# A change to a kernel

A Trainium2 kernel in raw Bass. Each change is traced through the code before it is run; then its result is given, and at the end why.

## The inputs

From the reference program:

~~~python
D_MODEL = 1024
BATCH = 1
SEQ = 256
DEPTH = 2
D_FF = 2816
NORM_EPS = 1e-6
N_BRANCH = 4
GDN_HEADS = 4
GDN_DK = 64
GDN_DV = 64
GDN_CONV = 4
GDN_CHUNK = 64
S5_GROUPS = 16
S5_GROUP_WIDTH = 16
S5_STATE = 64
S5_WIDTH = S5_GROUPS * S5_GROUP_WIDTH
LRU_WIDTH = 256
LRU_BLOCKS = 4
LRU_BLOCK_WIDTH = LRU_WIDTH // LRU_BLOCKS
LRU_CONV = 4
LRU_C = 8.0
RET_HEADS = 4
RET_DK = 64
RET_DV = 64
RET_CHUNK = 128
ROPE_BASE = 10000.0
BRANCH_WIDTH = 256
IN_SPLITS = (
    GDN_HEADS * (2 * GDN_DK + GDN_DV),
    GDN_HEADS * GDN_DV,
    GDN_HEADS,
    GDN_HEADS,
    S5_WIDTH,
    LRU_WIDTH,
    LRU_WIDTH,
    RET_HEADS * RET_DK,
    RET_HEADS * RET_DK,
    RET_HEADS * RET_DV,
    RET_HEADS * RET_DV,
    N_BRANCH * D_MODEL,
)
N_IN = sum(IN_SPLITS)
kernel_name = "hybrid_gdn_s5_rglru_retnet_macaron"
F32 = jnp.float32
~~~

The reference program's inputs, by name, type and shape:

~~~text
x: float32 [1, 256, 1024]
positions: int32 [1, 256]
ffn1_norm: float32 [2, 1024]
ffn1_w_gate: float32 [2, 1024, 2816]
ffn1_w_up: float32 [2, 1024, 2816]
ffn1_w_down: float32 [2, 2816, 1024]
mix_norm: float32 [2, 1024]
w_in: float32 [2, 1024, 6920]
gdn_conv_w: float32 [2, 4, 768]
gdn_a_log: float32 [2, 4]
gdn_dt_bias: float32 [2, 4]
gdn_norm_w: float32 [2, 64]
s5_lambda_re: float32 [2, 16, 64]
s5_lambda_im: float32 [2, 16, 64]
s5_b_re: float32 [2, 16, 64, 16]
s5_b_im: float32 [2, 16, 64, 16]
s5_c_re: float32 [2, 16, 16, 64]
s5_c_im: float32 [2, 16, 16, 64]
s5_d: float32 [2, 16, 16]
s5_log_dt: float32 [2, 16]
s5_w_glu: float32 [2, 256, 256]
s5_b_glu: float32 [2, 256]
lru_conv_w: float32 [2, 4, 256]
lru_conv_b: float32 [2, 256]
lru_w_a: float32 [2, 4, 64, 64]
lru_b_a: float32 [2, 256]
lru_w_i: float32 [2, 4, 64, 64]
lru_b_i: float32 [2, 256]
lru_lambda: float32 [2, 256]
ret_norm_w: float32 [2, 256]
w_branch: float32 [2, 4, 256, 1024]
w_out: float32 [2, 1024, 1024]
ffn2_norm: float32 [2, 1024]
ffn2_w_gate: float32 [2, 1024, 2816]
ffn2_w_up: float32 [2, 1024, 2816]
ffn2_w_down: float32 [2, 2816, 1024]
final_norm: float32 [1024]
~~~

## The kernel

This version passes the check below. Parts that the changes do not touch are left out, as marked.

~~~python
import math
import numpy as np
import concourse.bass as bass
from concourse import mybir
from contextlib import ExitStack
F32 = mybir.dt.float32
F32R = mybir.dt.float32r
ALU = mybir.AluOpType
ACT = mybir.ActivationFunctionType
P = 128
SEQ, DM, DFF, DEPTH = 256, 1024, 2816, 2
KD = DM // P
# ... lines 13 to 19 stand in the diff
SLOTS = 4
SLOT = 1024
LEVELS = 6
# ... lines 23 to 26 left out
PI_C = [float(np.float32(x)) for x in (6.28125, 0.0019350051879882812, 3.0199159819567e-07)]
# ... lines 28 to 31 left out
for _name, _n in [("n1", 8), ("nm", 8), ("n2", 8), ("gconv", 24), ("dtb", 1), ("alog", 1), ("gnorm", 1),
# ... lines 33 to 35 left out
    PCOLS[_name] = (_at, _at + _n)
    _at += _n
NPAR = _at
# ... lines 39 to 46 stand in the diff
EARLY = CCOLS["bo"][0]
PROJ = ["ba", "qkv0", "qkv1", "qkv2", "lx", "ly", "su", "z", "rq", "rk", "rg", "rv"]
SLAB = 53152
# ... lines 50 to 82 left out
for _i, (_name, _, _) in enumerate(PIECES):
    UNIT_PIECES.setdefault(_name.split(".")[0], []).append(_i)
UNIT_ORDER = list(UNIT_PIECES)
PIECE_AT = {}
_at = 0
for _name, _n, _ in PIECES:
# ... lines 89 to 99 left out
LEVEL_UNITS = [()] + [("xt", "ty")] * (LEVELS - 2) + [("ty",)]
SIDE = ([("lr", "act"), ("li", "act"), ("l2q", "act"), ("l2k", "act"), ("rowt", "act"), ("eb", "act"),
         ("ktr", "dve"), ("vtr", "dve")]
        + [(n, "dve") for n in ("gb0", "gb1", "kk0", "bb0", "kk1", "bb1", "qk0", "qk1")]
        + [u for lv in range(LEVELS) for u in
           ([(f"t0_{lv}", "act"), (f"t1_{lv}", "act")]
            + [(f"{n}{hp}_{lv}", "dve") for hp in range(2) for n in LEVEL_UNITS[lv]]
            + [(f"pq{s}", "dve") for s in ([2 * lv, 2 * lv + 1] if lv < 4 else [])]
            + ([("rotq", "dve"), ("rotk", "dve")] if lv == 4 else []))]
        + [("u", "act"), ("w", "act"),
           ("su0", "dve"), ("sc0", "dve"), ("sc1", "dve"),
           ("ws1", "dve"), ("oi1", "act"), ("su1", "dve"), ("sc2", "dve"), ("sc3", "dve"),
           ("ws2", "dve"), ("oi2", "act"), ("su2", "dve"), ("ro", "act"),
           ("ws3", "dve"), ("oi3", "act"), ("glu", "act"), ("rm", "dve"),
           ("oa0", "dve"), ("oa1", "dve"), ("rv2", "act"), ("gs", "act")])
class Units:
    def __init__(self, order, banks):
        self.order, self.banks = order, banks
        self.index = {name: i for i, (name, _) in enumerate(order)}
    def bank(self, name):
        return self.banks[self.index[name] % len(self.banks)]
    def ready(self, name):
        return self.index[name] + 1
# ... lines 123 to 125 left out
    def taken(self, name):
        i = self.index[name]
        return sum(1 for _, e in self.order[:i + 1] if e == self.order[i][1])
def trunk(nc, weights, params, consts, positions, x_in, y_out):
    ctx = ExitStack()
    with ctx:
# ... lines 132 to 134 left out
        def sb(name, cols, dt=F32, over=None, skip=0):
            if over is None:
# ... lines 137 to 139 left out
            else:
                place[name] = place[over] + skip
# ... lines 142 to 147 stand in the diff
        whi, wlo = sb("whi", SLOTS * SLOT, F32R), sb("wlo", SLOTS * SLOT, F32R)
        cst = sb("cst", NCST)
        par = sb("par", NPAR)
        wide = sb("wide", 32 * SEQ)[:].rearrange("p (k t) -> p k t", k=32)
        hh = two("hh", MF, dt=F32R, over="wide")
# ... lines 153 to 157 left out
        qkv = two("qkv", 6)
# ... lines 159 to 162 left out
        flat8 = two("flat8", 8)
        brh = sb("brh", 8 * SEQ, F32R, over="flat8")[:].rearrange("p (n k t) -> p n k t", n=NB, k=2)
# ... lines 165 to 178 stand in the diff
        brl = [two("brl0", dt=F32R, over="qkv"), two("brl1", dt=F32R, over="qkv", skip=2 * SEQ),
# ... lines 180 to 191 stand in the diff
        ybank = psum[7]
        once = {n: nc.alloc_semaphore(n) for n in ("small_loads", "x_load", "tables_load", "pre_dve", "remainders", "pre_act", "pre_pool", "fin_dve", "fin_act",
                                                   "fin_pe", "stored")}
        per_layer = {}
        def S(name):
            if name not in per_layer:
                per_layer[name] = nc.alloc_semaphore(name)
            return per_layer[name]
        def par_(name, a=0, b=None):
            lo, hi = PCOLS[name]
            return par[:, lo + a:(lo + b if b is not None else hi)]
# ... lines 203 to 210 stand in the diff
        ones = cst_("one").to_broadcast([P, P])
        sm = {}
        for i, n in enumerate(["dt", "lrdt", "th", "mag", "n1", "r1", "r2", "sn", "cs", "ai", "nr", "den", "cre",
# ... lines 214 to 217 left out
        one_col = cst_("one")
# ... lines 219 to 257 left out
                link(nc.vector.tensor_scalar(ang, ang, cst_("freq"), None, ALU.mult))
# ... lines 259 to 273 left out
        with nc.Fori(0, DEPTH) as layer:
            with nc.Block() as block:
                @block.sync
                def _(sp):
                    layer_params = params[bass.ds(layer, 1), :, :].rearrange("a p n -> (a p) n")
                    sp.dma_start(par[:, 0:NORMS], layer_params[:, 0:NORMS]).then_inc(S("norms"), 16)
                    for i, (name, n, _) in enumerate(PIECES):
                        if i >= RAW_SLOTS:
                            sp.wait_ge(*low_ready(i - RAW_SLOTS))
                        at = PIECE_AT[name]
# ... lines 284 to 288 left out
                def _(pe):
                    mm = nc.tensor.matmul
# ... lines 291 to 303 left out
                    def side_bank(name):
                        if side.previous(name):
                            who = side.previous(name)
                            pe.wait_ge(S(f"side_{who[1]}"), side.taken(who[0]))
                        return side.bank(name)
# ... lines 309 to 387 left out
                    pe.wait_ge(S("rows"), 1)
# ... lines 389 to 411 left out
                    for unit, q0 in (("ktr", 2), ("vtr", 4)):
                        ps = side_bank(unit)
                        for j in range(2):
                            for t in range(2):
                                last = nc.tensor.transpose(ps[:, j * 256 + t * P:j * 256 + (t + 1) * P], qkv[:, q0 + t, j * P:(j + 1) * P], ident)
# ... lines 417 to 434 stand in the diff
                    gate(1)
                    against_k("kk0", 2, 0)
# ... lines 437 to 443 left out
                    def s5_in(s):
# ... lines 445 to 447 left out
                        mm(ps[:, SEQ:512], par_("sbi", c, c + P)[r], su[r, s // 4, :], start=True, stop=True).then_inc(S("side"), 1)
                    def s5_out(s):
# ... lines 450 to 454 left out
                        mm(o, par_("sci", s * 32, s * 32 + 32), xs[:, 1, :], start=False, stop=True, tile_position=(0, q)).then_inc(S("s5y"), 1)
                    pe.wait_ge(S("main_act"), main.taken("su"))
                    for lv in range(LEVELS):
                        for hp in range(2):
                            if lv == 0:
                                pe.wait_ge(S("y_first"), hp + 1)
                            else:
                                pe.wait_ge(S("lowc"), 2 * lv + hp + 1)
                            if lv == 1:
                                pe.wait_ge(S("side_act"), side.taken(f"t{hp}_0"))
                            if lv > 1:
                                pe.wait_ge(S("side_dve"), side.taken(f"xt{hp}_{lv - 1}"))
# ... lines 467 to 476 stand in the diff
                            if lv:
                                pe.wait_ge(S("side_act"), side.taken(f"t{hp}_{lv}"))
                            if lv > 1:
                                pe.wait_ge(S("side_dve"), side.taken(f"ty{hp}_{lv - 1}"))
                            for n in LEVEL_UNITS[lv]:
                                ps = side_bank(f"{n}{hp}_{lv}")
# ... lines 483 to 489 stand in the diff
                            s5_in(2 * lv + 1)
                        if 0 < lv < 5:
                            s5_out(2 * lv - 2)
                            s5_out(2 * lv - 1)
                        if lv == 4:
                            pe.wait_ge(S("main_act"), main.taken("rv"))
                            for unit, src in (("rotq", rq), ("rotk", rk)):
                                ps = side_bank(unit)
                                for t in range(2):
                                    last = mm(ps[:, t * SEQ:(t + 1) * SEQ], cst_("perm"), src[:, t, :], start=True, stop=True)
                                last.then_inc(S("side"), 1)
                    gate(10)
                    pe.wait_ge(S("side_dve"), side.taken(f"ty1_{LEVELS - 1}"))
                    ps = side_bank("u")
                    for h in range(NH):
# ... lines 505 to 518 stand in the diff
                        if n == 0:
                            pe.wait_ge(S("side_act"), side.taken("u"))
                        else:
                            pe.wait_ge(S("side_dve"), side.taken(f"ws{n}"))
                        ps = side_bank(f"su{n}")
                        for t in range(2):
                            last = mm(ps[:, t * P:(t + 1) * P], kdec[r, j, t * P:(t + 1) * P], uu[r, j, t * P:(t + 1) * P], start=True, stop=True)
                        last.then_inc(S("side"), 1)
                    def from_state(n):
                        r0 = 64 * (n % 2)
                        c = slice(64 * n, 64 * n + 64)
                        pe.wait_ge(S("side_dve"), side.taken(f"su{n - 1}"))
                        pe.wait_ge(S("side_act"), side.taken("w"))
                        ps = side_bank(f"ws{n}")
                        for t in range(2):
                            last = mm(ps[r0:r0 + 64, t * P:(t + 1) * P], wT[:, t, c], state[:, t, :], start=True, stop=True)
                        last.then_inc(S("side"), 1)
                        ps = side_bank(f"oi{n}")
                        for t in range(2):
                            last = mm(ps[:, t * 64:(t + 1) * 64], state[:, t, :], qdec[:, t, c], start=True, stop=True)
                        last.then_inc(S("side"), 1)
                    def scores(h):
                        t, r = h // 2, slice(64 * (h % 2), 64 * (h % 2) + 64)
                        ps = side_bank(f"sc{h}")
                        mm(ps[:, 0:SEQ], rk[r, t, 0:P], rq[r, t, :], start=True, stop=True)
                        mm(ps[:, SEQ:384], rk[r, t, P:SEQ], rq[r, t, P:SEQ], start=True, stop=True).then_inc(S("side"), 1)
# ... lines 545 to 562 left out
                    pe.wait_ge(S("side_dve"), side.taken("sc3"))
# ... lines 564 to 573 left out
                    ps = side_bank("glu")
                    for o in range(2):
                        for k in range(2):
                            c = k * 256 + o * P
                            last = mm(ps[:, o * SEQ:(o + 1) * SEQ], par_("wglu", c, c + P), tmpE[:, k, :], start=(k == 0), stop=(k == 1))
                    last.then_inc(S("side"), 1)
                    pe.wait_ge(S("side_act"), side.taken("ro"))
                    means("rm", tmpB)
                    half("g13", 0)
                    pe.wait_ge(S("side_dve"), side.taken("ws3"))
                    for j in range(2):
# ... lines 585 to 591 stand in the diff
                    half("g13", 1)
                    pe.wait_ge(S("go_sq"), 1)
                    means("gs", tmpD)
# ... lines 595 to 614 left out
                def _(act):
# ... lines 616 to 647 left out
                    def rms(norm, which):
                        for j, unit in enumerate((f"ssq{norm}a", f"ssq{norm}b")):
                            act.wait_ge(S("main"), main.ready(unit))
# ... lines 651 to 655 left out
                    def silus(f, ms):
                        for m in ms:
                            ahead(f"gu{f}_{m}")
                            act.wait_ge(S("main"), main.ready(f"gu{f}_{m}"))
# ... lines 660 to 702 left out
                    for i in range(3):
                        ahead(f"qkv{i}")
                        act.wait_ge(S("main"), main.ready(f"qkv{i}"))
                        A(qkvp[:, 2 * i:2 * i + 2, 3:], halves(main.bank(f"qkv{i}")[:]), ACT.Identity).then_inc(S("main_act"), 1)
# ... lines 707 to 712 left out
                    def copied(unit, dst):
                        ahead(unit)
                        act.wait_ge(S("main"), main.ready(unit))
                        A(dst, halves(main.bank(unit)[:]), ACT.Identity).then_inc(S("main_act"), 1)
# ... lines 717 to 721 left out
                    A(qkvp[:, :, 3:], qkv, ACT.Tanh, scale=0.5).then_inc(S("conv_t"), 1)
# ... lines 723 to 726 left out
                    A(mx_sq[:, 0:2, :], qkv[:, 0:2, :], ACT.Square, scale=0.5).then_inc(S("qk_sq"), 1)
                    A(mx_sq[:, 2:4, :], qkv[:, 2:4, :], ACT.Square, scale=0.5).then_inc(S("qk_sq"), 1)
                    ahead("rq")
                    for unit, dst, hb in (("lr", tmpB, hba), ("li", tmpD, hbi)):
                        act.wait_ge(S("side"), side.ready(unit))
                        A(dst[:, 0, :], side.bank(unit)[:, 0:SEQ], ACT.Tanh, scale=0.5, bias=hb[:, 0:1])
                        A(dst[:, 1, :], side.bank(unit)[:, SEQ:512], ACT.Tanh, scale=0.5, bias=hb[:, 1:2]).then_inc(S("side_act"), 1)
# ... lines 734 to 741 left out
                    for unit, dst in (("l2q", mx_sq[:, 0:2, :]), ("l2k", mx_sq[:, 2:4, :])):
                        act.wait_ge(S("side"), side.ready(unit))
                        A(dst, halves(side.bank(unit)[:]), ACT.Sqrt, scale=float(DH), bias=eps_col).then_inc(S("side_act"), 1)
# ... lines 745 to 750 left out
                    act.wait_ge(S("side"), side.ready("rowt"))
                    A(rowT, halves(side.bank("rowt")[:, 0:SEQ]), ACT.Identity).then_inc(S("side_act"), 1)
                    copied("rv", rv)
                    def gate(i):
                        ahead(f"g{i}")
                        act.wait_ge(S("main"), main.ready(f"g{i}"))
# ... lines 757 to 760 left out
                        A(gates[:, 2 * i:2 * i + 2, :], halves(main.bank(f"g{i}")[:]), ACT.Tanh, scale=0.5).then_inc(S("main_act"), 1)
                    ahead("g0")
                    act.wait_ge(S("side"), side.ready("eb"))
                    A(egb, halves(side.bank("eb")[:]), ACT.Exp).then_inc(S("side_act"), 1)
# ... lines 765 to 768 left out
                    for hp in range(2):
                        act.wait_ge(S("side_dve"), side.taken(f"gb{hp}"))
                        A(flat(dec)[:, hp, :], flat(dec)[:, hp, :], ACT.Exp).then_inc(S("dec"), 1)
                    gate(1)
                    gate(2)
                    gate(3)
# ... lines 775 to 781 stand in the diff
                    A(tmpE, tmpE, ACT.Tanh, scale=GELU_C).then_inc(S("s5gt"), 1)
                    act.wait_ge(S("side"), side.ready("u"))
                    A(uu, halves(side.bank("u")[:]), ACT.Identity).then_inc(S("side_act"), 1)
                    act.wait_ge(S("side"), side.ready("w"))
                    A(wT, halves(side.bank("w")[:]), ACT.Identity).then_inc(S("side_act"), 1)
                    gate(11)
                    def inter(n):
                        act.wait_ge(S("side"), side.ready(f"oi{n}"))
                        A(go[:, :, 64 * n:64 * n + 64], halves(side.bank(f"oi{n}")[:, 0:P]), ACT.Identity).then_inc(S("side_act"), 1)
                    inter(1)
# ... lines 792 to 795 left out
                    act.wait_ge(S("side"), side.ready("ro"))
                    A(tmpB, halves(side.bank("ro")[:]), ACT.Identity).then_inc(S("side_act"), 1)
# ... lines 798 to 800 left out
                    act.wait_ge(S("side"), side.ready("glu"))
                    A(tmpF[:, 0, :], side.bank("glu")[:, 0:SEQ], ACT.Tanh, scale=0.25, bias=hbg[:, 0:1])
                    A(tmpF[:, 1, :], side.bank("glu")[:, SEQ:512], ACT.Tanh, scale=0.25, bias=hbg[:, 1:2]).then_inc(S("side_act"), 1)
                    act.wait_ge(S("side_dve"), side.taken("rm"))
                    A(tmpC, tmpB, ACT.Square).then_inc(S("ro_sq"), 1)
                    act.wait_ge(S("side_dve"), side.taken("oa1"))
                    A(tmpD, go, ACT.Square).then_inc(S("go_sq"), 1)
                    act.wait_ge(S("side"), side.ready("rv2"))
                    A(tmpC, halves(side.bank("rv2")[:]), ACT.Sqrt, bias=eps_col).then_inc(S("side_act"), 1)
# ... lines 810 to 813 left out
                    act.wait_ge(S("side"), side.ready("gs"))
                    A(tmpD, halves(side.bank("gs")[:]), ACT.Sqrt, bias=eps_col).then_inc(S("side_act"), 1)
# ... lines 816 to 826 left out
                def _(pool):
                    tt = nc.gpsimd.tensor_tensor
                    def low_parts(names):
                        for i in [i for i in BY_POOL if PIECES[i][0].split(".")[0] in names]:
                            pool.wait_ge(S("high"), i + 1)
                            tt(slot(wlo, i), slot(raw, i), r32(slot(whi, i)), ALU.subtract).then_inc(S("low_pool"), 1)
                    def low_inputs(which):
                        for k in range(1, KD, 2):
                            pool.wait_ge(S("xh"), which * KD + k + 1)
                            tt(xl[:, k, :], flat8[:, k, :], r32(xh[:, k, :]), ALU.subtract).then_inc(S("normed_pool"), 1)
                    def low_branch(n, src):
                        pool.wait_ge(S("branch_high"), {2: 1, 1: 2}[n])
                        tt(brl[n], src, r32(brh[:, n]), ALU.subtract).then_inc(S(f"branch{n}"), 1)
                    def level_blocks(lv):
                        for hp in range(2):
                            if lv == 0:
                                pool.wait_ge(S("side_dve"), side.taken(f"qk{hp}"))
                            elif lv == 1:
                                pool.wait_ge(S("y_first"), hp + 1)
# ... lines 846 to 852 stand in the diff
                        if s >= 1:
                            pool.wait_ge(S("s5x"), s)
                        if s >= 2:
                            pool.wait_ge(S("s5y"), s - 1)
                        tt(xs, ss, over(cosE[:, s, :], 2), ALU.mult)
                        tt(s5n, ss, over(sinE[:, s, :], 2), ALU.mult).then_inc(S("pool"), 1)
                        pool.wait_ge(S("pool"), s + 1)
                        tt(xs[:, 0, :], xs[:, 0, :], s5n[:, 1, :], ALU.subtract)
                        tt(xs[:, 1, :], xs[:, 1, :], s5n[:, 0, :], ALU.add).then_inc(S("s5x"), 1)
# ... lines 862 to 879 left out
                    tt(ta, tb, ta, ALU.subtract).then_inc(S("turns"), 1)
# ... lines 881 to 884 left out
                    tt(tb, tb, ta, ALU.subtract).then_inc(S("turns"), 1)
                    low_inputs(1)
                    low_parts(PROJ + [f"g{i}" for i in range(4)])
                    pool.wait_ge(once["tables_load"], 16)
# ... lines 889 to 895 stand in the diff
                            level_blocks(lv + 1)
                        if lv + 2 == LEVELS:
                            pool.wait_ge(S("lowc"), 2 * LEVELS)
                            nc.gpsimd.memset(state, 0.0).then_inc(S("state_zero"), 1)
# ... lines 900 to 903 left out
                    pool.wait_ge(S("side_dve"), side.taken("su2"))
# ... lines 905 to 910 left out
                def _(dve):
# ... lines 912 to 918 left out
                    def split_to(n):
                        for i in [i for i in BY_DVE if split[0] <= i < n]:
                            dve.wait_ge(S("high"), i + 1)
                            V.tensor_tensor(slot(wlo, i), slot(raw, i), r32(slot(whi, i)), ALU.subtract).then_inc(S("low_dve"), 1)
# ... lines 923 to 925 left out
                    def low_input(which, k):
                        if k % 2 == 0:
                            dve.wait_ge(S("xh"), which * KD + k + 1)
                            V.tensor_tensor(xl[:, k, :], flat8[:, k, :], r32(xh[:, k, :]), ALU.subtract).then_inc(S("normed_dve"), 1)
                    def normed(norm, which, wname):
                        dve.wait_ge(S("main_act"), main.taken(f"ssq{norm}b"))
                        V.reciprocal(inv_rms, rms_col).then_inc(S("inv_rms"), 1)
                        dve.wait_ge(S("main"), main.ready(f"inv{norm}"))
# ... lines 934 to 940 left out
                    def low_hidden(f, m):
                        dve.wait_ge(S("hh"), MF * (f - 1) + m + 1)
                        V.tensor_tensor(hl[:, m, :], tmpC[:, m % 2, :], r32(hh[:, m, :]), ALU.subtract).then_inc(S("hidden"), 1)
# ... lines 944 to 955 left out
                    def down(units, scale):
                        for j, unit in enumerate(units):
                            ahead(unit)
                            dve.wait_ge(S("main"), main.ready(unit))
# ... lines 960 to 966 left out
                    one = cst_("one").to_broadcast([P, SEQ])
# ... lines 968 to 1045 left out
                        last = V.tensor_tensor_scan(tmpC[:, 0, c], cst_("one").to_broadcast([P, 64]), tmpC[:, 1, c], 0.0, ALU.mult, ALU.add)
# ... lines 1047 to 1057 left out
                    V.tensor_copy(rows[96:100, :], tmpF[96:100, 1, :]).then_inc(S("rows"), 1)
# ... lines 1059 to 1088 left out
                    V.scalar_tensor_tensor(qkv, qkvp[:, :, 3:], 1.0, qkv, ALU.add, ALU.mult).then_inc(S("silu_q"), 1)
# ... lines 1090 to 1092 left out
                    dve.wait_ge(S("side_act"), side.taken("li"))
# ... lines 1094 to 1113 left out
                    dve.wait_ge(S("side_act"), side.taken("l2k"))
# ... lines 1115 to 1118 left out
                    V.scalar_tensor_tensor(qkv[:, 2:4, :], qkv[:, 2:4, :], 0.5, mx_sq[:, 2:4, :], ALU.mult, ALU.mult).then_inc(S("k_normed"), 1)
# ... lines 1120 to 1124 left out
                    dve.wait_ge(S("side_act"), side.taken("eb"))
                    V.tensor_tensor(qdec, qkv[:, 0:2, :], egb, ALU.mult).then_inc(S("dve_q"), 1)
                    dve.wait_ge(S("side"), side.ready("ktr"))
                    dve.wait_ge(S("side_act"), side.taken("rowt"))
# ... lines 1129 to 1136 left out
                    last.then_inc(S("side_dve"), 1)
                    dve.wait_ge(S("side"), side.ready("vtr"))
# ... lines 1139 to 1141 left out
                    last.then_inc(S("side_dve"), 1)
                    def branch(n, src):
                        link(V.tensor_copy(brh[:, n], src))
                        V.tensor_tensor(brl[n], src, r32(brh[:, n]), ALU.subtract).then_inc(S(f"branch{n}"), 1)
                    ahead("g1")
                    dve.wait_ge(once["tables_load"], 16)
                    for hp in range(2):
                        ps = side.bank(f"gb{hp}")
# ... lines 1150 to 1172 stand in the diff
                        if s:
                            dve.wait_ge(S("s5s"), s)
                        V.tensor_tensor(tmpA, ps, over(cosE[:, s, :], 2), ALU.mult)
                        V.tensor_tensor(tmpB, ps, over(sinE[:, s, :], 2), ALU.mult).then_inc(S("side_dve"), 1)
                        dve.wait_ge(S("side_dve"), side.taken(f"pq{s}"))
                        V.tensor_tensor(tmpA[:, 0, :], tmpA[:, 0, :], tmpB[:, 1, :], ALU.add)
                        link(V.tensor_tensor(tmpA[:, 1, :], tmpA[:, 1, :], tmpB[:, 0, :], ALU.subtract))
# ... lines 1180 to 1187 left out
                    for lv in range(LEVELS):
                        ahead(f"g{4 + lv}")
                        for hp in range(2):
                            for n in LEVEL_UNITS[lv]:
# ... lines 1192 to 1198 stand in the diff
                        if lv == 4:
                            dve.wait_ge(S("s5s"), NST)
                            for i, (unit, src) in enumerate((("rotq", rq), ("rotk", rk))):
                                dve.wait_ge(S("side"), side.ready(unit))
                                if i:
                                    dve.wait_ge(S("rotated"), i)
                                V.tensor_tensor(tmpA, halves(side.bank(unit)[:]), over(ropes, 2), ALU.mult).then_inc(S("side_dve"), 1)
                                link(V.tensor_tensor(src, src, over(ropec, 2), ALU.mult))
                                dve.wait_ge(S("side_dve"), side.taken(unit))
# ... lines 1208 to 1215 left out
                    def state_up(n):
                        ps = side.bank(f"su{n}")
                        dve.wait_ge(S("side"), side.ready(f"su{n}"))
# ... lines 1219 to 1229 left out
                        last.then_inc(S("side_dve"), 1)
                    def values(n):
                        r, j = slice(64 * (n % 2), 64 * (n % 2) + 64), n // 2
                        dve.wait_ge(S("side"), side.ready(f"ws{n}"))
                        V.tensor_tensor(uu[r, j, :], uu[r, j, :], side.bank(f"ws{n}")[r, 0:256], ALU.subtract).then_inc(S("side_dve"), 1)
                    def masked(h):
                        dve.wait_ge(S("side"), side.ready(f"sc{h}"))
                        mask = cst_("rmask", SEQ * h, SEQ * (h + 1))
                        V.tensor_tensor(scm[:, h, 0:SEQ], side.bank(f"sc{h}")[:, 0:SEQ], mask, ALU.mult)
                        V.tensor_tensor(scm[:, h, SEQ:384], side.bank(f"sc{h}")[:, SEQ:384], mask[:, 0:P], ALU.mult).then_inc(S("side_dve"), 1)
# ... lines 1240 to 1256 left out
                    dve.wait_ge(S("side_act"), side.taken("ro"))
                    dve.wait_ge(S("side"), side.ready("rm"))
                    V.tensor_tensor(tmpB, tmpB, halves(side.bank("rm")[:]), ALU.subtract).then_inc(S("side_dve"), 1)
                    ahead("g13")
                    dve.wait_ge(S("side_act"), side.taken("oi3"))
                    for j in range(2):
                        dve.wait_ge(S("side"), side.ready(f"oa{j}"))
                        ps = halves(side.bank(f"oa{j}")[:, 0:256])
                        if j == 0:
                            V.tensor_copy(go[:, :, 0:64], ps[:, :, 0:64])
                            V.tensor_tensor(go[:, :, 64:P], go[:, :, 64:P], ps[:, :, 64:P], ALU.add).then_inc(S("side_dve"), 1)
                        else:
                            V.tensor_tensor(go[:, :, P:SEQ], go[:, :, P:SEQ], ps, ALU.add).then_inc(S("side_dve"), 1)
                    dve.wait_ge(S("side_act"), side.taken("glu"))
                    dve.wait_ge(S("s5g"), 1)
                    link(V.scalar_tensor_tensor(tmpF, tmpF, 1.0, tmpE, ALU.add, ALU.mult))
                    V.tensor_scalar(tmpF, tmpF, 0.25, None, ALU.mult).then_inc(S("s5_done"), 1)
                    dve.wait_ge(S("side_act"), side.taken("rv2"))
# ... lines 1275 to 1281 left out
                    dve.wait_ge(S("side_act"), side.taken("gs"))
# ... lines 1283 to 1294 left out
                    def low_merged(m):
                        dve.wait_ge(S("sum_high"), m + 1)
                        V.tensor_tensor(xl[:, m, :], ret[:, m, :], r32(xh[:, m, :]), ALU.subtract).then_inc(S("merged"), 1)
                    for m in range(KD):
# ... lines 1299 to 1302 left out
                        for ab, t in enumerate(pair_ab):
                            unit = f"mg{m}{'ab'[ab]}"
                            dve.wait_ge(S("main"), main.ready(unit))
                            V.scalar_tensor_tensor(t, gbr[:, 2 * ab:2 * ab + 2, m, :], 1.0, halves(main.bank(unit)[:]), ALU.add, ALU.mult).then_inc(S("main_dve"), 1)
# ... lines 1307 to 1347 left out
                    nc.vector.scalar_tensor_tensor(ret[:, k, :], x[:, k, :], cst_("fnorm", k, k + 1), psum[2][:, 0:SEQ], ALU.mult, ALU.mult).then_inc(once["fin_dve"], 1)
# ... lines 1349 to 1379 left out
        pair(f"qkv{i}", tiles(col["qkv"][:, 256 * i:256 * i + 256]))
# ... lines 1381 to 1394 left out
def _params(a, l):
    p = np.zeros((P, NPAR), np.float32)
    def put(name, v):
        lo, hi = PCOLS[name]
        p[:, lo:hi] = v.reshape(P, hi - lo)
# ... lines 1400 to 1437 left out
def _constants(fnorm):
    c = np.zeros((P, NCST), np.float32)
    def put(name, v):
        lo, hi = CCOLS[name]
        c[:, lo:hi] = np.asarray(v, np.float64).reshape(P, hi - lo)
    i = np.arange(P)
# ... lines 1444 to 1453 stand in the diff
    for r in range(P):
        if r % 64 < 32:
            perm[r + 32, r] = -1.0
        else:
            perm[r - 32, r] = 1.0
    put("perm", perm)
    rmask = np.zeros((P, 4, SEQ))
# ... lines 1461 to 1487 left out
~~~

## The check

Each version is built for the chip and then run in the instruction-level simulator with its race detector on. The run must end, and the outputs must be finite and agree with the reference within bounds. A version can fail by a data race, a semaphore race, a deadlock, NaN or inf, wrong values, a read of memory that it has not written, or a refusal by the build. The simulator fills memory that was never written with NaN and refuses most reads of bytes that still belong to an earlier tile.

## Change 1, to the kernel above

~~~diff
--- before.py
+++ after.py
@@ -13,7 +13,8 @@
 MF = DFF // P
 NB = 4
 NH, DH = 4, 64
-NCH = SEQ // 64
+CH = 64
+NCH = SEQ // CH
 NST = 8
 EPS = 1e-6
 RAW_SLOTS = 3
@@ -39,8 +40,8 @@
 NORMS = PCOLS["gconv"][0]
 CCOLS = {}
 _at = 0
-for _name, _n in [("ident", 128), ("one", 1), ("freq", 1), ("fnorm", 8), ("bo", 128), ("incl", 128),
-                  ("lev", 128 * LEVELS), ("perm", 128), ("rmask", 4 * 256)]:
+for _name, _n in [("ident", 128), ("one", 1), ("freq", 1), ("fnorm", 8), ("bo", 128), ("ident2", 64), ("incl", 64),
+                  ("lev", 64 * LEVELS), ("perm", 128), ("rmask", 4 * 256)]:
     CCOLS[_name] = (_at, _at + _n)
     _at += _n
 NCST = _at
@@ -142,6 +143,8 @@
             return nc.alloc_sbuf_tensor_at(name, [P, cols], dt, offset=base + 4 * place[name])
         def two(name, n=2, t=SEQ, dt=F32, over=None, skip=0):
             return sb(name, n * t, dt, over, skip)[:].rearrange("p (k t) -> p k t", k=n)
+        def halves(ap, n=2):
+            return ap.rearrange("p (k t) -> p k t", k=n)
         x = sb("x", KD * SEQ)[:].rearrange("p (k t) -> p k t", k=KD)
         xh, xl = two("xh", KD, dt=F32R), two("xl", KD, dt=F32R)
         raw = sb("raw", RAW_SLOTS * SLOT)
@@ -165,14 +168,16 @@
         big = sb("big", 24 * SEQ)
         hl = two("hl", MF, dt=F32R, over="big")
         def mats(i):
-            return big[:, i * 8 * P:(i + 1) * 8 * P].rearrange("p (h t j c) -> p h t j c", h=2, t=2, j=2)
+            return big[:, i * 8 * CH:(i + 1) * 8 * CH].rearrange("p (h t j c) -> p h t j c", h=2, t=2, j=2)
         dec, attn, low, my, mx, mt = (mats(i) for i in range(6))
         lowc = dec
         flat = lambda m: m.rearrange("p h t j c -> p h (t j c)")
+        half_rows = [slice(CH * b, CH * b + CH) for b in range(2)]
         kbe, kdec, vb = (qkvp[:, 2 * i:2 * i + 2, 3:] for i in range(3))
-        uu = big[:, 22 * SEQ:24 * SEQ].rearrange("p (k t) -> p k t", k=2)
-        wT = big[:, 8 * SEQ:10 * SEQ].rearrange("p (k t) -> p k t", k=2)
-        state = big[:, 10 * SEQ:11 * SEQ].rearrange("p (t c) -> p t c", t=2)
+        mx_sq = halves(big[:, 12 * SEQ:16 * SEQ], 4)
+        scm = halves(big[:, 12 * SEQ:12 * SEQ + 4 * 384], 4)
+        uu, wT = halves(big[:, 18 * SEQ:20 * SEQ]), halves(big[:, 20 * SEQ:22 * SEQ])
+        state = halves(big[:, 22 * SEQ:23 * SEQ])
         egb, qdec = two("egb"), two("qdec")
         rows, rowT = two("rows", 1)[:, 0, :], two("rowT", 2, P)
         tmpA, tmpB, tmpC, tmpD, tmpE, tmpF = (two("tmp" + c) for c in "ABCDEF")
@@ -180,12 +185,10 @@
                two("brl2", dt=F32R, over="egb"), two("brl3", dt=F32R, over="qkv", skip=4 * SEQ)]
         small = sb("small", 176)
         ropec, ropes = two("ropec", 1)[:, 0, :], two("ropes", 1)[:, 0, :]
-        mx_sq = mx.rearrange("p h t j c -> p (h t j c)").rearrange("p (k t) -> p k t", k=4)
         turns_a, turns_b = flat8, ret
         squared = flat8
         s5n = lxp[:, :, 3:]
         go = ly
-        scm = big[:, 16 * SEQ:16 * SEQ + 4 * 384].rearrange("p (h c) -> p h c", h=4)
         psum = [ctx.enter_context(nc.psum_tensor(f"bank{i}", [P, 512], F32)) for i in range(8)]
         main = Units(MAIN, psum[0:4])
         side = Units(SIDE, psum[4:7])
@@ -203,8 +206,6 @@
         def cst_(name, a=0, b=None):
             lo, hi = CCOLS[name]
             return cst[:, lo + a:(lo + b if b is not None else hi)]
-        def halves(ap, n=2):
-            return ap.rearrange("p (k t) -> p k t", k=n)
         def over(ap, n):
             return ap.unsqueeze(1).to_broadcast([P, n, ap.shape[-1]])
         ident, bo = cst_("ident"), cst_("bo")
@@ -417,18 +418,22 @@
                         last.then_inc(S("side"), 1)
                     def over_all(unit, row, hp):
                         ps = side_bank(unit)
+                        at = rows.rearrange("p (j b c) -> p j b c", j=2, b=2)
                         for t in range(2):
                             h = 2 * t + hp
-                            last = mm(ps[:, t * SEQ:(t + 1) * SEQ], ident[:, row + h:row + h + 1].to_broadcast([P, P]), rows, start=True, stop=True)
+                            for b in range(2):
+                                last = mm(halves(ps[half_rows[b], t * P:(t + 1) * P]), ident[:, row + h:row + h + 1].to_broadcast([P, CH]),
+                                          at[:, :, b, :], start=True, stop=True)
                         last.then_inc(S("side"), 1)
                     def against_k(unit, q0, hp):
                         ps = side_bank(unit)
                         r = slice(64 * hp, 64 * hp + 64)
                         for t in range(2):
                             for j in range(2):
-                                c = slice(j * P, (j + 1) * P)
-                                o = (t * 2 + j) * P
-                                last = mm(ps[:, o:o + P], qkv[r, 2 + t, c], qkv[r, q0 + t, c], start=True, stop=True)
+                                for b in range(2):
+                                    c = slice(j * P + b * CH, j * P + b * CH + CH)
+                                    o = (t * 2 + j) * CH
+                                    last = mm(ps[half_rows[b], o:o + CH], qkv[r, 2 + t, c], qkv[r, q0 + t, c], start=True, stop=True)
                         last.then_inc(S("side"), 1)
                     over_all("gb0", 0, 0)
                     over_all("gb1", 0, 1)
@@ -467,10 +472,9 @@
                             ps = side_bank(f"t{hp}_{lv}")
                             for i in range(4):
                                 t, j = i // 2, i % 2
-                                if lv == 0:
-                                    last = nc.tensor.transpose(ps[:, i * P:(i + 1) * P], my[:, hp, t, j, :], ident)
-                                else:
-                                    last = mm(ps[:, i * P:(i + 1) * P], lowc[:, hp, t, j, :], mx[:, hp, t, j, :], start=True, stop=True)
+                                for rb in half_rows:
+                                    a, b = (my[rb, hp, t, j, :], cst_("ident2")[rb]) if lv == 0 else (lowc[rb, hp, t, j, :], mx[rb, hp, t, j, :])
+                                    last = mm(ps[rb, i * CH:(i + 1) * CH], a, b, start=True, stop=True)
                             last.then_inc(S("side"), 1)
                         gate(4 + lv)
                         for hp in range(2):
@@ -483,7 +487,8 @@
                                 for i in range(4):
                                     t, j = i // 2, i % 2
                                     a, b = (my, mt) if n == "xt" else (mt, my)
-                                    last = mm(ps[:, i * P:(i + 1) * P], a[:, hp, t, j, :], b[:, hp, t, j, :], start=True, stop=True)
+                                    for rb in half_rows:
+                                        last = mm(ps[rb, i * CH:(i + 1) * CH], a[rb, hp, t, j, :], b[rb, hp, t, j, :], start=True, stop=True)
                                 last.then_inc(S("side"), 1)
                         if lv < 4:
                             s5_in(2 * lv)
@@ -505,14 +510,16 @@
                         t, hp = h // 2, h % 2
                         for j in range(2):
                             o = j * 256 + h * DH
-                            last = mm(ps[:, o:o + DH], my[:, hp, t, j, :], vb[:, j, h * DH:(h + 1) * DH], start=True, stop=True)
+                            for rb in half_rows:
+                                last = mm(ps[rb, o:o + DH], my[rb, hp, t, j, :], vb[rb, j, h * DH:(h + 1) * DH], start=True, stop=True)
                     last.then_inc(S("side"), 1)
                     ps = side_bank("w")
                     for h in range(NH):
                         t, hp = h // 2, h % 2
                         for j in range(2):
-                            o = t * SEQ + j * P
-                            last = mm(ps[64 * hp:64 * hp + 64, o:o + P], kbe[:, j, h * DH:(h + 1) * DH], my[:, hp, t, j, :], start=True, stop=True)
+                            for b, rb in enumerate(half_rows):
+                                o = t * SEQ + j * P + b * CH
+                                last = mm(ps[64 * hp:64 * hp + 64, o:o + CH], kbe[rb, j, h * DH:(h + 1) * DH], my[rb, hp, t, j, :], start=True, stop=True)
                     last.then_inc(S("side"), 1)
                     def state_up(n):
                         j, r = n // 2, slice(64 * (n % 2), 64 * (n % 2) + 64)
@@ -585,7 +592,9 @@
                         ps = side_bank(f"oa{j}")
                         for h in range(NH):
                             t, q = h // 2, 64 * (h % 2)
-                            last = mm(ps[q:q + 64, t * P:(t + 1) * P], uu[:, j, h * DH:(h + 1) * DH], attn[:, h % 2, t, j, :], start=True, stop=True)
+                            for b, rb in enumerate(half_rows):
+                                o = t * P + b * CH
+                                last = mm(ps[q:q + 64, o:o + CH], uu[rb, j, h * DH:(h + 1) * DH], attn[rb, h % 2, t, j, :], start=True, stop=True)
                         last.then_inc(S("side"), 1)
                     pe.wait_ge(S("ro_sq"), 1)
                     means("rv2", tmpC)
@@ -775,7 +784,7 @@
                     for lv in range(LEVELS):
                         for hp in range(2):
                             act.wait_ge(S("side"), side.ready(f"t{hp}_{lv}"))
-                            A(flat(mt if lv else mx)[:, hp, :], side.bank(f"t{hp}_{lv}")[:], ACT.Identity).then_inc(S("side_act"), 1)
+                            A(flat(mt if lv else mx)[:, hp, :], side.bank(f"t{hp}_{lv}")[:, 0:SEQ], ACT.Identity).then_inc(S("side_act"), 1)
                         gate(4 + lv)
                     gate(10)
                     act.wait_ge(S("s5gin"), 1)
@@ -846,7 +855,7 @@
                             else:
                                 pool.wait_ge(S("side"), side.ready(f"t{hp}_{lv - 1}"))
                             tt(lowc[:, hp].rearrange("p t j c -> p (t j) c"), low[:, hp].rearrange("p t j c -> p (t j) c"),
-                               over(cst_("lev", lv * P, (lv + 1) * P), 4), ALU.mult).then_inc(S("lowc"), 1)
+                               over(cst_("lev", lv * CH, (lv + 1) * CH), 4), ALU.mult).then_inc(S("lowc"), 1)
                     def s5_back(s):
                         ss, xs = (tmpC, tmpD)[s % 2], (tmpE, tmpF)[s % 2]
                         pool.wait_ge(S("s5s"), s + 1)
@@ -889,7 +898,7 @@
                     level_blocks(0)
                     for hp in range(2):
                         pool.wait_ge(S("lowc"), hp + 1)
-                        tt(my[:, hp].rearrange("p t j c -> p (t j) c"), over(ident, 4), lowc[:, hp].rearrange("p t j c -> p (t j) c"),
+                        tt(my[:, hp].rearrange("p t j c -> p (t j) c"), over(cst_("ident2"), 4), lowc[:, hp].rearrange("p t j c -> p (t j) c"),
                            ALU.subtract).then_inc(S("y_first"), 1)
                     for lv in range(LEVELS):
                         if lv + 1 < LEVELS:
@@ -1150,23 +1159,23 @@
                         dve.wait_ge(S("side"), side.ready(f"gb{hp}"))
                         for t in range(2):
                             for j in range(2):
-                                o = (t * 2 + j) * P
+                                o = (t * 2 + j) * CH
                                 h = 2 * t + hp
-                                last = V.tensor_scalar(dec[:, hp, t, j, :], ps[:, o:o + P], rowT[:, j, h:h + 1], 0.0, ALU.subtract, ALU.min)
+                                last = V.tensor_scalar(dec[:, hp, t, j, :], ps[:, o:o + CH], rowT[:, j, h:h + 1], 0.0, ALU.subtract, ALU.min)
                         last.then_inc(S("side_dve"), 1)
                     tj = lambda m, hp: m[:, hp].rearrange("p t j c -> p (t j) c")
                     for hp in range(2):
                         dve.wait_ge(S("dec"), hp + 1)
                         link(V.tensor_tensor(tj(dec, hp), tj(dec, hp), over(cst_("incl"), 4), ALU.mult))
                         dve.wait_ge(S("side"), side.ready(f"kk{hp}"))
-                        V.tensor_tensor(flat(low)[:, hp, :], side.bank(f"kk{hp}")[:], flat(dec)[:, hp, :], ALU.mult).then_inc(S("side_dve"), 1)
+                        V.tensor_tensor(flat(low)[:, hp, :], side.bank(f"kk{hp}")[:, 0:SEQ], flat(dec)[:, hp, :], ALU.mult).then_inc(S("side_dve"), 1)
                         dve.wait_ge(S("side_dve"), side.taken(f"kk{hp}"))
                         dve.wait_ge(S("side"), side.ready(f"bb{hp}"))
-                        V.tensor_tensor(flat(low)[:, hp, :], side.bank(f"bb{hp}")[:], flat(low)[:, hp, :], ALU.mult).then_inc(S("side_dve"), 1)
+                        V.tensor_tensor(flat(low)[:, hp, :], side.bank(f"bb{hp}")[:, 0:SEQ], flat(low)[:, hp, :], ALU.mult).then_inc(S("side_dve"), 1)
                     ahead("g2")
                     for hp in range(2):
                         dve.wait_ge(S("side"), side.ready(f"qk{hp}"))
-                        V.tensor_tensor(flat(attn)[:, hp, :], side.bank(f"qk{hp}")[:], flat(dec)[:, hp, :], ALU.mult).then_inc(S("side_dve"), 1)
+                        V.tensor_tensor(flat(attn)[:, hp, :], side.bank(f"qk{hp}")[:, 0:SEQ], flat(dec)[:, hp, :], ALU.mult).then_inc(S("side_dve"), 1)
                     def s5_state(s):
                         ps = halves(side.bank(f"pq{s}")[:])
                         dve.wait_ge(S("side"), side.ready(f"pq{s}"))
@@ -1192,7 +1201,7 @@
                                 m = mx if n == "xt" else my
                                 unit = f"{n}{hp}_{lv}"
                                 dve.wait_ge(S("side"), side.ready(unit))
-                                V.tensor_tensor(flat(m)[:, hp, :], flat(m)[:, hp, :], side.bank(unit)[:], ALU.subtract).then_inc(S("side_dve"), 1)
+                                V.tensor_tensor(flat(m)[:, hp, :], flat(m)[:, hp, :], side.bank(unit)[:, 0:SEQ], ALU.subtract).then_inc(S("side_dve"), 1)
                         if lv < 4:
                             s5_state(2 * lv)
                             s5_state(2 * lv + 1)
@@ -1444,10 +1453,11 @@
     put("ident", np.eye(P))
     put("one", np.ones(P))
     put("bo", (i[:, None] // 64 == i[None] // 64) / 64.0)
-    put("incl", (i[:, None] // 64 == i[None] // 64) & (i[:, None] <= i[None]))
+    m, cc = i[:, None] % CH, np.arange(CH)[None]
+    put("ident2", m == cc)
+    put("incl", m <= cc)
     lev = []
     for s in (1, 2, 4, 8, 16, 32):
-        m, cc = i[:, None], i[None]
         lev.append((m // (2 * s) == cc // (2 * s)) & (m % (2 * s) < s) & (cc % (2 * s) >= s))
     put("lev", np.stack(lev, axis=1))
     perm = np.zeros((P, P))
~~~

### Trace

1. The diff, in order.
- `CH = 64`, and `NCH = SEQ // CH` stays 4.
- Constants: `ident2` 64 is new, `incl` 128 to 64, `lev` 768 to 384.
- `halves` is defined earlier.
- `mats(i)` is 512 columns wide instead of 1024. `half_rows` is new. `mx_sq`, `scm`, `uu`, `wT` and `state` move inside `big`.
- PE: `over_all`, `against_k`, `t*`, `xt/ty`, `u`, `w` and `oa` are split into 64-row halves.
- ACT and DVE read PSUM columns 0:256. Pool uses `ident2` and 64-wide `lev`.
- The host builds `ident2`, `incl` and `lev` with `m = i % 64`. No semaphore changes.

2. Map of `big` (6144 columns). The six matrices take 0:3072. `mx_sq` takes 3072:4096, `scm` 3072:4608, `uu` 4608:5120, `wT` 5120:5632 and `state` 5632:5888. Only `mx_sq` and `scm` overlap each other. `hl` covers 0:5632. Total space shrinks, since `NCST` loses 384 columns.

3. Does `scm` overwrite a live `mx_sq`? DVE uses `mx_sq[:, 2:4]` in the line ending `k_normed`, long before `masked(0)`, which waits for `side.ready("sc0")`. PE's l2q and l2k reads precede that unit in its queue, and ACT's square roots precede the later DVE reads through `side.taken("l2k")`. Closed.

4. Does `uu`, now inside `hl`, meet FFN traffic? ACT writes `uu` after `side.ready("u")`, a PE increment issued after the first FFN's matmuls. MATMULs complete in program order. The second FFN's `hl` is written by DVE, which has earlier waited for `side.ready("oa1")`, the last reader of `uu`. Closed. `state` lies beyond `hl`. Its memset has a wait on `lowc`, and the previous layer's readers lie behind that layer's block end.

5. Constants. `lev` stacks six [128,64] arrays on axis 1, giving 128 x 384. `incl` broadcasts [128,1] with [1,64]. Both fit `put`. Row 70 of `ident2` has m = 6 and its one at column 6, so both halves hold an identity. Is `ident2` loaded before PE reads it? It lies after `EARLY`. Pool waits for `tables_load` 16, then writes `my` and increments `y_first`, and PE waits for `S("y_first"), hp + 1`. That chain orders the read.

6. `over_all`. For t=0, b=0 the output is rows 0:64, columns 0:128 as [64,2,64], the weights are [128,64] and the moving operand is `at[:, :, 0, :]` [128,2,64]. For b=1 it is rows 64:128. The last trip, t=1, b=1, fills columns 128:256. DVE reads `o = (t * 2 + j) * CH`, at most 192:256. The token at row 64b+c of block j matches `rowT[:, j, h]`. Values agree with the old diagonal blocks.

7. `against_k`. hp=1, t=1, j=1, b=1: c = 192:256, o = 192, output rows 64:128, operands both from partition 64. All eight matmuls of a unit use one row tile (64*hp). Two column tiles share the bank, in disjoint partitions, which the Trainium skill's PSUM page permits. `flat(low)[:, hp, :]` is 256 wide, matching `[:, 0:SEQ]`.

8. Level units. At lv=0, `my[rb].T @ ident2[rb]` is the transpose of each block. At lv=3 and lv=5, `lowc[rb].T @ mx[rb]` and `my[rb].T @ mt[rb]` are the diagonal blocks of the old product, whose off-diagonal blocks were zero. ACT copies 256 columns, all written (i=3 ends at 256). Each matmul has `start=True, stop=True`, so a cleared written-bit damages no open group. The inherited waits cover the same names.

9. Do the level units collide on the PE? Half 0 uses rows 0:64 and writes quadrants 0 and 1. Half 1 uses rows 64:128 and writes quadrants 2 and 3. The Trainium skill's PSUM page quotes the vendor that different row tiles may not access one bank together, while its measured collision is stated per bank and quadrant. By the measured form these stay apart. By the vendor's form they do not. `u` has the same shape. Open by the stricter reading only.

10. `w`. The lines are
`for b, rb in enumerate(half_rows):` and
`last = mm(ps[64 * hp:64 * hp + 64, o:o + CH], kbe[rb, ...], my[rb, ...])`.
For h=0, j=0: b=0 contracts partitions 0:64 and writes rows 0:64, columns 0:64. b=1 contracts partitions 64:128 and writes rows 0:64, columns 64:128. Bank and quadrants are the same, row tiles differ, the two are back to back, and no wait stands between them. For h=3, j=1 the pair writes rows 64:128, columns 384:448 and 448:512. Before the change one K=128 matmul filled the whole array.

11. Is that pair ordered by the queue? The PSUM page says TensorE writes from different row tiles of one tiling mode into one bank and quadrant raise `PSUM_COLLISION` at four or more fp32 columns, and that software must synchronise them. Here each has 64 columns. Completion in program order does not keep the two streams apart, since tiles on distinct row groups run concurrently with starts a few ns apart. The single `.then_inc(S("side"), 1)` comes after all sixteen. Nothing closes this one.

12. `oa`. `mm(ps[q:q + 64, o:o + CH], uu[rb, ...], attn[rb, ...])` with b=0 and b=1 repeats the pattern: same q, columns 0:64 then 64:128, row tiles 0 and 64. The numbers are right (o at most 192, and DVE reads 0:256), but the bank sharing is the same fault.

13. Other engines. Pool touches only SBUF, with [P,4,64] operands on both sides. ACT writes `wT` and `uu` in their old shapes. `lowc` aliases `dec` behind `side.taken("qk")` as before. No added wait could form a cycle.

14. Weighing. Shapes, addresses, constants and arithmetic all trace correctly, so values and deadlock are unlikely. The one unclosed matter is a PSUM bank conflict between row tiles: possible by the vendor's wording from `t0_0`, and by the measured rule at `w`, then at `oa`. Whether the race detector models two PE row tiles in one bank is not shown, and that leaves a large chance of passing. The forecast is a bank conflict, with considerable doubt.

Verdict before the run: it fails with a data race (chance of passing: 49 in 100).

### Result

The version failed with a data race.

~~~text
PsumBankConflict: PSUM bank conflict (core 0): PE WRITE(bank4) and the earlier PE WRITE(bank4) both use PSUM bank 4, partitions 0-31, and nothing orders them: the earlier instruction is PE instruction #3063 and engine PE is only synchronized with PE instructions through #2998. PSUM collision: two Tensor Engine matmuls from different row tiles (stationary operands at SBUF partitions 0 and 64, tiling mode 64x64) write the same PSUM bank quadrant (partitions 0-63 and 0-63) without ordering. The PE array runs different row tiles of one tiling mode concurrently; on trn2 this is NRT error 1004 (PSUM_COLLISION) at 4 or more fp32 columns per matmul and silently wrong sums at 1-2 columns.
Prior Instruction I-4801 :  PE Matmult wait:S[side_dve]>=37 out=[dt.float32@bank4_set:[[512, 64], [1, 64]]] in=[dt.float32@big_69_set+1536:[[6144, 64], [1, 64]], dt.float32@qkvp_60_set+3:[[1554, 64], [1, 64]]] start_tensor_calc=True stop_tensor_calc=True tile_size=(64, 64) tile_position=(0, 0) 
Current Instruction I-4802 :  PE Matmult out=[dt.float32@bank4_set+64:[[512, 64], [1, 64]]] in=[dt.float32@big_69_set+394752:[[6144, 64], [1, 64]], dt.float32@qkvp_60_set+99459:[[1554, 64], [1, 64]]] start_tensor_calc=True stop_tensor_calc=True tile_size=(64, 64) tile_position=(64, 0) 
~~~

## Trying a fix

Step 10 found this fault: instructions I-4801 and I-4802 are its h=0, j=0 pair of `w` in bank4, at positions (0, 0) and (64, 0). Step 12 names the same slip in `oa`. Each bank needs a completion wait between its row tiles.

~~~diff
--- before.py
+++ after.py
@@ -515,8 +515,11 @@
                     last.then_inc(S("side"), 1)
                     ps = side_bank("w")
-                    for h in range(NH):
-                        t, hp = h // 2, h % 2
-                        for j in range(2):
-                            for b, rb in enumerate(half_rows):
+                    for b, rb in enumerate(half_rows):
+                        if b:
+                            last.then_inc(S("row_tile"), 1)
+                            pe.wait_ge(S("row_tile"), 1)
+                        for h in range(NH):
+                            t, hp = h // 2, h % 2
+                            for j in range(2):
                                 o = t * SEQ + j * P + b * CH
                                 last = mm(ps[64 * hp:64 * hp + 64, o:o + CH], kbe[rb, j, h * DH:(h + 1) * DH], my[rb, hp, t, j, :], start=True, stop=True)
@@ -591,7 +594,10 @@
                     for j in range(2):
                         ps = side_bank(f"oa{j}")
-                        for h in range(NH):
-                            t, q = h // 2, 64 * (h % 2)
-                            for b, rb in enumerate(half_rows):
+                        for b, rb in enumerate(half_rows):
+                            if b:
+                                last.then_inc(S("row_tile"), 1)
+                                pe.wait_ge(S("row_tile"), j + 2)
+                            for h in range(NH):
+                                t, q = h // 2, 64 * (h % 2)
                                 o = t * P + b * CH
                                 last = mm(ps[q:q + 64, o:o + CH], uu[rb, j, h * DH:(h + 1) * DH], attn[rb, h % 2, t, j, :], start=True, stop=True)
~~~

All row-tile-0 matmuls of a bank now complete before its row-tile-64 matmuls start, in `w`, `oa0` and `oa1`. PE raises `row_tile` to 1, 2 and 3 and waits for each count after issuing its increment, so no cycle arises. Output slices and arithmetic stay the same. The risks are the likely, unprinted per-layer reset of names made by `S`, the semaphore total, and a later fault that the first one hid. Passing is likely. Chance of passing: 88 in 100.

The patched version passed the check.

The run confirms that the waits close the reported conflict at `w`, though the patched version was not run on a chip. The patch cures the fault: the second row half starts only after the first has completed. The hunk in `oa` rests on the same rule, and no run tested it alone. What it gives up is the overlap of the two halves in `w`, `oa0` and `oa1`; the split into 64-row halves stays.

## Why change 1 failed

The deciding rule is in the message and in the Trainium skill's PSUM page: row tiles of one tiling mode must not write one bank and quadrant unordered. The page measures error 1004 at four or more columns, and these have 64, so a chip is harmed. Before the change one K=128 matmul per `h`, `j` contracted both halves: one instruction in one row tile, with no second stream to order.

The trace in hindsight. Steps 10 and 11 decided it. Step 8 is false in one place: "at lv=3 and lv=5" it gives "`my[rb].T @ mt[rb]`", but level 5 has only `ty`, whose operands are `(mt, my)`, so the product is `mt[rb].T @ my[rb]`. Step 10 ends with a false remark: the old K=128 matmul did not fill "the whole array", since its stationary operand `kbe[:, j, h * DH:(h + 1) * DH]` has 64 columns, so it took all 128 rows but half the columns. Step 9's doubt is settled for the detector: the level units and `u` come earlier, were not reported, and remain unchanged in the patched version; each half writes its own quadrants. The vendor sentence about a whole bank stays stricter than the message and the measured rule. For `state`, step 4 leans on the layer's block end, whose ordering no printed line shows.

To carry over. When matmuls come to stand in different row tiles, as when a K=128 matmul is split into two 64-row contractions, check whether they write the same 32-partition quadrant of one PSUM bank. If they do and have one tiling mode, give each row tile its own bank or order the two with a wait on completion or an explicit drain, since neither disjoint columns nor queue order helps.
